# A change to a kernel

A Trainium2 kernel in raw Bass. Each change is traced through the code before it is run; then its result is given, and at the end why.

## The inputs

From the reference program:

~~~python
D_MODEL = 1024
BATCH = 1
SEQ = 1024
DEPTH = 1
CHUNK = 64
HEAD_DIM = 64
NORM_EPS = 1e-6
SB_HEADS = 4
SB_BLOCK = 128
SWA_HEADS = 4
SWA_KV_HEADS = 2
SWA_GROUP = SWA_HEADS // SWA_KV_HEADS
SWA_WINDOW = 128
SWA_WINDOW_CHUNKS = SWA_WINDOW // CHUNK
GLA_HEADS = 4
GLA_DK = 64
GLA_DV = 128
GLA_GATE_RANK = 16
GLA_GATE_TAU = 16.0
SB_W = SB_HEADS * HEAD_DIM
SWA_QW = SWA_HEADS * HEAD_DIM
SWA_KVW = SWA_KV_HEADS * HEAD_DIM
GLA_KW = GLA_HEADS * GLA_DK
GLA_VW = GLA_HEADS * GLA_DV
MIX_W = SB_W + SWA_QW + GLA_VW
IN_SPLITS = (SB_W, SB_W, SB_W, SWA_QW, SWA_KVW, SWA_KVW, GLA_KW, GLA_KW, GLA_VW, GLA_VW, GLA_GATE_RANK)
IN_W = sum(IN_SPLITS)
PEER_HEADS = 8
PEER_KEYS = 128
PEER_EXPERTS = PEER_KEYS * PEER_KEYS
PEER_DQ = 256
PEER_TOPK = 16
PEER_TOKEN_BLOCK = 128
kernel_name = "hybrid_sb_swa_gla_peer_trunk"
F32 = jnp.float32
_drawn_inputs = setup_inputs
def setup_inputs(seed: int = 0) -> dict:
    key = jax.random.key(seed)
    ks = jax.random.split(key, 20)
    n = jax.random.normal
    L, D = DEPTH, D_MODEL
    return {
        "x": n(ks[0], (BATCH, SEQ, D), F32),
        "c": n(ks[1], (BATCH, D), F32),
        "w_ada": n(ks[2], (L, D, 6 * D), F32) * (0.3 * D ** -0.5),
        "b_ada": n(ks[3], (L, 6 * D), F32) * 0.01,
        "g_norm_mix": 1.0 + 0.02 * n(ks[4], (L, D), F32),
        "w_in": n(ks[5], (L, D, IN_W), F32) * D ** -0.5,
        "g_q": 1.0 + 0.02 * n(ks[6], (L, HEAD_DIM), F32),
        "g_k": 1.0 + 0.02 * n(ks[7], (L, HEAD_DIM), F32),
        "sinks": 0.5 * n(ks[8], (L, SWA_HEADS), F32),
        "w_gla_a": n(ks[9], (L, GLA_GATE_RANK, GLA_KW), F32) * GLA_GATE_RANK ** -0.5,
        "b_gla_a": 0.01 * n(ks[10], (L, GLA_KW), F32),
        "g_mix_out": 1.0 + 0.02 * n(ks[11], (L, MIX_W), F32),
        "w_out": n(ks[12], (L, MIX_W, D), F32) * MIX_W ** -0.5,
        "g_norm_ffn": 1.0 + 0.02 * n(ks[13], (L, D), F32),
        "w_peer_q": n(ks[14], (L, D, PEER_HEADS * PEER_DQ), F32) * D ** -0.5,
        "peer_keys": n(ks[15], (L, 2, PEER_KEYS, PEER_DQ // 2), F32) * (PEER_DQ // 2) ** -0.5,
        "peer_u": n(ks[16], (L, PEER_EXPERTS, D), F32) * D ** -0.5,
        "peer_v": n(ks[17], (L, PEER_EXPERTS, D), F32),
    }
def setup_inputs(seed=0):
    import zlib
    import numpy as np
    out = dict(_drawn_inputs(seed))
    spreads = {}
    factors = {'b_ada': 3.414,
     'g_norm_mix': 6.988,
     'g_q': 8.0,
     'g_k': 8.0,
     'sinks': 8.0,
     'w_gla_a': 3.623,
     'b_gla_a': 64.0,
     'g_mix_out': 21.594,
     'g_norm_ffn': 26.198}
    for name, (base, spread) in spreads.items():
        noise = np.random.default_rng([zlib.crc32(name.encode()), seed]).standard_normal(out[name].shape)
        drawn = base * np.exp(spread * noise) if base else spread * noise
        out[name] = __import__('jax').numpy.asarray(drawn.astype(out[name].dtype))
    for name, factor in factors.items():
        out[name] = (out[name] * factor).astype(out[name].dtype)
    return out
~~~

## The kernel

This version passes the check below. Parts that the changes do not touch are left out, as marked.

~~~python
from contextlib import ExitStack
import numpy as np
import concourse.bass as bass
from concourse import mybir
F32 = mybir.dt.float32
F32R = mybir.dt.float32r
U32 = mybir.dt.uint32
ALU = mybir.AluOpType
ACT = mybir.ActivationFunctionType
AX = mybir.AxisListType
P = 128
T = 1024
NT = T // P
D = 1024
KD = D // P
HALF = 512
EPS = 1e-6
HD = 64
H = 4
DV = 128
CHUNK = 64
RANK = 16
TAU = 16.0
PH = 8
KEYS = 128
TOPK = 16
NEG = -1.0e30
SOFT_LINEAR = 30.0
NFM = 8
TMW = 256
NTM = 7
TM_SBV, TM_SWQ, TM_SWK, TM_SWV, TM_GV, TM_GG = 0, 256, 512, 640, 768, 1280
QKG = 6
SWA_ORDER = (0, 2, 1, 3)
NA = 4
NB_TILES = NT - NA
TA = NA * P
TBD = NB_TILES * P
PICKS = P * NA
class Steps:
    def __init__(self, eng, sem):
        self.eng, self.sem, self.n = eng, sem, 0
# ... lines 43 to 56 left out
def allocators(nc, ctx):
    def sb(name, shape, dt=F32):
        return ctx.enter_context(nc.sbuf_tensor(name, shape, dt))
    def ps(name, shape, dt=F32):
        return ctx.enter_context(nc.psum_tensor(name, shape, dt))
    def sem(name):
        TAKEN.append(nc.alloc_semaphore(name))
        return TAKEN[-1]
    return sb, ps, sem
class Norm:
    def __init__(self, nc, ctx, k, src, which, hi, lo, tag):
        sb, ps, sem = allocators(nc, ctx)
        self.nc, self.k, self.src, self.which, self.hi, self.lo = nc, k, src, which, hi, lo
        self.x = sb(tag + "x", [P, 4, D])
        self.square = sb(tag + "square", [P, D])
        self.ssq = sb(tag + "ssq", [P, NT])
        self.std = sb(tag + "std", [P, NT])
        self.rstd = sb(tag + "rstd", [P, NT])
        self.eps = sb(tag + "eps", [P, 1])
        self.xn = sb(tag + "xn", [P, 2, D])
        self.full = sb(tag + "full", [P, 2, KD, P])
        self.turned = ps(tag + "turned", [P, 2, KD, P])
        self.x_in = [sem(tag + f"x_in{b}") for b in range(4)]
        (self.ssq_ready, self.std_ready, self.rstd_ready, self.normed, self.turned_ready, self.full_ready,
         self.hi_ready, self.lo_ready, self.eps_ready) = map(
            sem, [tag + n for n in ("ssq_ready", "std_ready", "rstd_ready", "normed", "turned_ready", "full_ready",
                                    "hi_ready", "lo_ready", "eps_ready")])
    def columns(self, parts, n):
        per = NT // len(parts)
        return parts[n // per][:, :, n % per * P:(n % per + 1) * P]
    def load(self, sp, n):
        if n >= 4:
            sp.wait_ge(self.normed, n - 3)
        sp.dma_start(self.x[:, n % 4], self.src[n * P:(n + 1) * P, :]).then_inc(self.x_in[n % 4], 16)
    def deviation(self, act, n):
        act.wait_ge(self.x_in[n % 4], 16 * (n // 4 + 1))
        if n == 0:
            act.wait_ge(self.eps_ready, 1)
        self.nc.scalar.activation(self.square[:], self.x[:, n % 4], ACT.Square,
                                  accum_out=self.ssq[:, n:n + 1]).then_inc(self.ssq_ready, 1)
        act.wait_ge(self.ssq_ready, n + 1)
        self.nc.scalar.activation(self.std[:, n:n + 1], self.ssq[:, n:n + 1], ACT.Sqrt, bias=self.eps[:, 0:1],
                                  scale=1.0 / D).then_inc(self.std_ready, 1)
    def split_high(self, act, n):
        act.wait_ge(self.full_ready, n + 1)
        self.nc.scalar.activation(self.columns(self.hi, n), self.full[:, n % 2], ACT.Copy).then_inc(self.hi_ready, 1)
    def prepare(self, dve):
        self.nc.vector.memset(self.eps[:], EPS).then_inc(self.eps_ready, 1)
    def normalise(self, dve, n):
        dve.wait_ge(self.std_ready, n + 1)
        dve.wait_ge(self.x_in[n % 4], 16 * (n // 4 + 1))
        self.nc.vector.reciprocal(self.rstd[:, n:n + 1], self.std[:, n:n + 1]).then_inc(self.rstd_ready, 1)
        dve.wait_ge(self.rstd_ready, n + 1)
        if n >= 2:
            dve.wait_ge(self.turned_ready, n - 1)
        self.nc.vector.tensor_scalar(self.xn[:, n % 2], self.x[:, n % 4], self.rstd[:, n:n + 1], None,
                                     ALU.mult).then_inc(self.normed, 1)
    def modulate(self, dve, n):
        dve.wait_ge(self.turned_ready, n + 1)
        if n >= 2:
            dve.wait_ge(self.lo_ready, n - 1)
        for j in range(KD):
            last = self.nc.vector.tensor_scalar(self.full[:, n % 2, j], self.turned[:, n % 2, j],
                                                self.k.scale[:, self.which, j:j + 1],
                                                self.k.shift[:, self.which, j:j + 1], ALU.mult, ALU.add)
        last.then_inc(self.full_ready, 1)
    def split_low(self, pool, n):
        pool.wait_ge(self.hi_ready, n + 1)
        self.nc.gpsimd.tensor_tensor(self.columns(self.lo, n), self.full[:, n % 2],
                                     self.columns(self.hi, n).bitcast(F32), ALU.subtract).then_inc(self.lo_ready, 1)
    def turn(self, pe, n):
        pe.wait_ge(self.normed, n + 1)
        if n >= 2:
            pe.wait_ge(self.full_ready, n - 1)
        for j in range(KD):
            mm = self.nc.tensor.transpose(self.turned[:, n % 2, j], self.xn[:, n % 2, j * P:(j + 1) * P],
                                          self.k.ident[:])
        mm.then_inc(self.turned_ready, 1)
    def on_scalar(self, act):
        self.deviation(act, 0)
        self.deviation(act, 1)
        for n in range(NT):
            if n + 2 < NT:
                self.deviation(act, n + 2)
            self.split_high(act, n)
    def on_vector(self, dve):
        self.normalise(dve, 0)
        self.normalise(dve, 1)
        for n in range(NT):
            self.modulate(dve, n)
            if n + 2 < NT:
                self.normalise(dve, n + 2)
# ... lines 149 to 177 stand in the diff
        norm = Norm(nc, ctx, k, d["x"], 0, (hi,), (lo,), "n1_")
        HJ = KD // 2
        BUF = 4
        c_raw = sb("c_raw", [P, KD])
        c_sig = sb("c_sig", [P, KD])
        c_act = k.c_act
        c_rep = sb("c_rep", [P, KD, P])
        b_col, g_col = k.b_col, k.g_col
        w = sb("w_ada_half", [P, BUF, KD, HALF])
        masked = sb("ada_masked", [P, HJ, P])
        column = sb("ada_column", [P, HJ])
        row = ps("mod_row", [P, BUF, HALF])
        w_in = [sem(f"ada_w_in{b}") for b in range(BUF)]
        const_in, c_in, small_in, c_sig_ready, c_ready, row_ready, row_taken, vec = map(sem, (
# ... lines 192 to 194 left out
        with nc.Block() as block:
            @block.sync
            def _(sp):
                def load_half(i):
                    m, h = halves[i]
                    src = d["w_ada"][:, m * D + h * HALF:m * D + (h + 1) * HALF].rearrange("(k p) n -> p k n", p=P)
                    sp.dma_start(w[:, i % BUF], src).then_inc(w_in[i % BUF], 16)
                sp.dma_start(c_raw[:], d["c_col"]).then_inc(c_in, 16)
                load_half(0)
                for dst, name in constants:
                    sp.dma_start(dst[:], d[name]).then_inc(const_in, 16)
                for dst, name in ((b_col, "b_ada_col"), (g_col, "g_norm_col")):
                    sp.dma_start(dst[:], d[name]).then_inc(small_in, 16)
                for which, dst in enumerate((k.gate1, k.gate2)):
                    sp.dma_start(dst[:], d["b_gate_rep"][:, which]).then_inc(small_in, 16)
# ... lines 210 to 216 left out
            def _(act):
                act.wait_ge(c_in, 16)
                nc.scalar.activation(c_sig[:], c_raw[:], ACT.Sigmoid).then_inc(c_sig_ready, 1)
                norm.on_scalar(act)
            @block.gpsimd
            def _(pool):
                norm.on_gpsimd(pool)
# ... lines 224 to 273 left out
def project_in(nc, k, d, hi, lo, fm, tm, lr_wide):
    with ExitStack() as ctx:
        sb, ps, sem = allocators(nc, ctx)
        raw = sb("w_in_raw", [P, 2, KD * TMW])
        whi = sb("w_in_hi", [P, 2, KD * TMW], F32R)
        wlo = sb("w_in_lo", [P, KD * TMW], F32R)
        out = ps("w_in_out", [P, 2, 2048])
        HJ = KD // 2
        BUFS = 4
# ... lines 283 to 292 left out
        hi_ready, lo_ready, done, evacuated = map(
            sem, ("w_in_hi_ready", "w_in_lo_ready", "w_in_done", "w_in_evacuated"))
# ... lines 295 to 313 left out
        with nc.Block() as block:
# ... lines 315 to 333 left out
            def _(act):
                for n, (kind, j, wide) in enumerate(jobs):
                    act.wait_ge(w_arrived[n % 2], 16 * (n // 2 + 1))
                    if n >= 2:
                        act.wait_ge(done, n - 1)
                    nc.scalar.activation(whi[:, n % 2, 0:KD * wide], raw[:, n % 2, 0:KD * wide],
                                         ACT.Copy).then_inc(hi_ready, 1)
                    if n >= 1:
                        evacuate(act, n - 1, 0)
                evacuate(act, len(jobs) - 1, 0)
# ... lines 344 to 389 left out
            def _(pe):
# ... lines 391 to 403 left out
                for n, (kind, j, wide) in enumerate(jobs):
# ... lines 405 to 411 left out
                    if kind == "tm":
                        for t in range(NT):
                            at = slice(t * P, (t + 1) * P)
                            low_weights_last = [(hi, wh), (lo, wh)] * KD + [(hi, wl)] * KD
                            for i, (a, b) in enumerate(low_weights_last):
                                if t == 0 and i == 2 * KD:
                                    pe.wait_ge(lo_ready, n + 1)
                                kk = i // 2 if i < 2 * KD else i - 2 * KD
                                mm = nc.tensor.matmul(out[:, n % 2, t * TMW:(t + 1) * TMW], a[:, kk, at], b[:, kk],
                                                      start=i == 0, stop=i == 3 * KD - 1)
                    else:
                        for s in range(2):
                            at = slice(s * HALF, (s + 1) * HALF)
                            for i, (a, b) in enumerate([(wh, hi), (wh, lo)] * KD + [(wl, hi)] * KD):
                                if s == 0 and i == 2 * KD:
                                    pe.wait_ge(lo_ready, n + 1)
                                kk = i // 2 if i < 2 * KD else i - 2 * KD
# ... lines 429 to 433 left out
def stick_breaking(nc, k, d, fm, tm, o, w_out):
    units = [(h, j) for h in range(H) for j in range(NT - 1, -1, -1)]
# ... lines 436 to 443 left out
    with ExitStack() as ctx:
        sb, ps, sem = allocators(nc, ctx)
# ... lines 446 to 449 left out
        square = sb("sb_square", [P, 2, D - H * HD])
        head_square = sb("sb_head_square", [P, NT, HD])
        ssq = sb("sb_ssq", [P, NT, 3 * H])
        std = sb("sb_std", [P, NT, 3 * H])
        rstd = sb("sb_rstd", [P, NT, 3 * H])
        eps = sb("sb_eps", [P, 1])
        z = ps("sb_z", [P, DEPTH, T])
        out = ps("sb_out", [P, 2, HALF])
        q_scaled, z_ready, capped, e_ready, l_ready, p_ready, run_ready, logw_ready, w_ready, pv_done, o_out, vec, \
            squared, summed, rooted, rstd_ready, head_summed, head_rooted, scaled, eps_ready = \
            map(sem, ("q_scaled", "z_ready", "capped", "e_ready", "l_ready", "p_ready", "run_ready", "logw_ready",
                      "w_ready", "pv_done", "o_out", "sb_vec", "sb_squared", "sb_summed", "sb_rooted", "sb_rstd_ready",
                      "sb_head_summed", "sb_head_rooted", "sb_scaled", "sb_eps_ready"))
# ... lines 463 to 469 stand in the diff
                    h, j = units[u]
                    rows = slice((h % 2) * HD, (h % 2 + 1) * HD)
                    if u >= DEPTH:
                        pe.wait_ge(w_ready, u - DEPTH + 1)
                    for a, b in banks(j):
                        mm = nc.tensor.matmul(z[:, u % DEPTH, a:b], fm[rows, 2 + h // 2, j * P:(j + 1) * P],
                                              fm[rows, h // 2, a:b], start=True, stop=False, skip_group_check=True)
                    mm.then_inc(z_ready, 1)
                def log_weights(u):
                    h, j = units[u]
                    pe.wait_ge(p_ready, u + 1)
                    for a, b in banks(j):
                        nc.tensor.matmul(z[:, u % DEPTH, a:b], k.neg_tri[:], sp_sb[:, u % 2, a:b], start=False,
# ... lines 483 to 511 left out
            def _(dve):
                s = Steps(dve, vec)
                nc.vector.memset(eps[:], EPS).then_inc(eps_ready, 1)
# ... lines 515 to 654 left out
        sb, ps, sem = allocators(nc, ctx)
        bias = sb("sw_bias", [P, H, W2])
# ... lines 657 to 666 left out
        raw = ps("sw_raw", [P, H, W2])
        turned = ps("sw_turned", [P, 2 * H, P])
# ... lines 669 to 681 left out
            def _(sp):
                sp.dma_start(bias[:], d["swa_bias"]).then_inc(sw_in, 16)
                sp.dma_start(sinks[:], d["sinks_rep"]).then_inc(sw_in, 16)
                sp.dma_start(k.mix_gain[:], d["g_mix_rep"]).then_inc(gain_in, 16)
            @block.gpsimd
            def _(pool):
                pool.wait_ge(gain_in, 16)
                pool.wait_ge(sig_ready, 1)
                for t in range(NT):
                    part = tm[:, t, TM_GG:TM_GG + H * DV]
                    nc.gpsimd.tensor_tensor(part, part, sig[:, t], ALU.mult).then_inc(silu_ready, 1)
                    pool.wait_ge(silu_ready, t + 1)
                    nc.gpsimd.tensor_tensor(part, part, k.mix_gain[:, D - H * DV:D], ALU.mult)
# ... lines 695 to 766 left out
                def turn(m):
                    pe.wait_ge(e_ready, m + 1)
                    if m >= 1:
                        pe.wait_ge(pt_ready, m)
                    for _, half in window(m):
                        for c in range(H):
                            mm = nc.tensor.transpose(turned[:, half * H + c], logit[:, m % 2, c, half * P:(half + 1) * P],
                                                     k.ident[:])
                    mm.then_inc(turned_ready, 1)
# ... lines 776 to 792 left out
def gated_linear(nc, k, d, fm, tm, lr, o):
    NC = T // CHUNK
    with ExitStack() as ctx:
        sb, ps, sem = allocators(nc, ctx)
# ... lines 797 to 812 left out
        ssq = sb("gl_ssq", [P, NT, QKG])
        rstd = sb("gl_rstd", [P, NT, QKG])
        eps = sb("gl_eps", [P, 1])
# ... lines 816 to 829 left out
        with nc.Block() as block:
            @block.sync
            def _(sp):
                for dst, name in ((wa, "w_gla_a"), (ba, "b_gla_col"), (fresh, "chunk_fresh"), (near, "gla_near"),
                                  (gains, "qk_gain_rep")):
                    sp.dma_start(dst[:], d[name]).then_inc(gl_in, 16)
# ... lines 836 to 897 left out
                def prepare(m):
                    update(2 * m)
                    if m < NT - 1:
                        update(2 * m + 1)
                    scores(m)
# ... lines 903 to 934 left out
            def _(dve):
# ... lines 936 to 944 left out
                for g in range(2):
                    dve.wait_ge(soft_ready, g + 1)
                    s.link(nc.vector.scalar_tensor_tensor(pre[:, g], soft[:, g], -1.0, pre[:, g], ALU.mult, ALU.min))
                    nc.vector.tensor_tensor_scan(cum[:, g], fresh[:], pre[:, g], 0.0, ALU.mult,
                                                 ALU.add).then_inc(cum_ready, 1)
                for g in range(2):
# ... lines 951 to 954 left out
                    ends = by_chunk[:, g, :, CHUNK - 1:CHUNK].to_broadcast([P, NC, CHUNK])
                    nc.vector.tensor_tensor(pre[:, g].rearrange("p (n c) -> p n c", c=CHUNK), ends, by_chunk[:, g],
                                            ALU.subtract).then_inc(diff_ready, 1)
                for t in range(NT):
                    dve.wait_ge(square_ready, t + 1)
                    nc.vector.tensor_reduce(ssq[:, t], square[:, t % 2], AX.X, ALU.add).then_inc(ssq_ready, 1)
# ... lines 961 to 963 left out
                def advance(n):
# ... lines 965 to 967 left out
                    for g in range(2):
                        for r in range(2):
                            rows = slice(r * HD, (r + 1) * HD)
                            new = upd[rows, n % 2, g, r * DV:(r + 1) * DV]
                            if n == 0:
                                last = nc.vector.tensor_copy(state[rows, 1, g], new)
                            else:
                                last = nc.vector.scalar_tensor_tensor(state[rows, n + 1, g], state[rows, n, g],
                                                                      decay[rows, g, n:n + 1], new, ALU.mult, ALU.add)
                    last.then_inc(state_ready, 1)
                for m in range(NT):
                    if m == 1:
                        dve.wait_ge(std_ready, 1)
                        nc.vector.reciprocal(rstd[:], ssq[:]).then_inc(rstd_ready, 1)
                    advance(2 * m)
                    if m < NT - 1:
                        advance(2 * m + 1)
                    dve.wait_ge(score_ready, m + 1)
                    if m >= 2:
# ... lines 987 to 1101 stand in the diff
AFTER_HEADS = 8
ROUTED = PH * PER_HEAD + AFTER_HEADS
assert ROUTED + STEPS * PER_STEP == KEYS
class Ahead:
    def __init__(self, nc, ctx, d, hi, lo, acts, tag, base):
        sb, ps, sem = allocators(nc, ctx)
        self.nc, self.src, self.hi, self.lo, self.acts, self.base = nc, d["peer_u"], hi, lo, acts, base
        self.u = sb(tag + "u", [P, 2, KD, P])
        self.uhi = sb(tag + "uhi", [P, 2, KD, P], F32R)
        self.ulo = sb(tag + "ulo", [P, 2, KD, P], F32R)
        self.out = sb(tag + "act", [P, 2, TA])
        self.ps = ps(tag + "dots", [P, 2, TA])
        self.u_in = [sem(tag + "u_in0"), sem(tag + "u_in1")]
        self.stored = [sem(tag + "stored0"), sem(tag + "stored1")]
        self.uhi_ready, self.ulo_ready, self.dots_ready, self.gelu_ready = (
            sem(tag + n) for n in ("uhi_ready", "ulo_ready", "dots_ready", "gelu_ready"))
    def load(self, sp, n, c):
        at = n + self.base
        src = self.src[at] if isinstance(n, int) else self.src[bass.ds(at, 1)].rearrange("a p k i -> (a p) k i")
        sp.dma_start(self.u[:, c], src).then_inc(self.u_in[c], 16)
# ... lines 1122 to 1124 left out
    def load_and_store(self, sp, n, c, more):
# ... lines 1126 to 1129 left out
        at = n + self.base
        dst = self.acts[at] if isinstance(n, int) else self.acts[bass.ds(at, 1)].rearrange("a i t -> (a i) t")
        sp.dma_start(dst, self.out[:, c]).then_inc(self.stored[c], 16)
    def stores_done(self, sp, count):
        for c in range(2):
            sp.wait_ge(self.stored[c], 16 * count // 2)
    def split_high(self, act, n, c, turn, first):
        act.wait_ge(self.u_in[c], 16 * turn + 16)
        if not first:
            act.wait_ge(self.dots_ready, n - 1)
        self.nc.scalar.activation(self.uhi[:, c], self.u[:, c], ACT.Copy).then_inc(self.uhi_ready, 1)
    def split_low(self, eng, n, c, first):
        eng.wait_ge(self.uhi_ready, n + 1)
        if not first:
            eng.wait_ge(self.dots_ready, n - 1)
        eng.tensor_tensor(self.ulo[:, c], self.u[:, c], self.uhi[:, c].bitcast(F32),
                          ALU.subtract).then_inc(self.ulo_ready, 1)
    def dots(self, pe, n, c, first):
# ... lines 1148 to 1150 left out
        for kk in range(KD):
            for b in (self.hi, self.lo):
                self.nc.tensor.matmul(self.ps[:, c], self.uhi[:, c, kk], b[:, kk],
                                      start=kk == 0 and b is self.hi, stop=False)
        pe.wait_ge(self.ulo_ready, n + 1)
        for kk in range(KD):
            mm = self.nc.tensor.matmul(self.ps[:, c], self.ulo[:, c, kk], self.hi[:, kk],
                                       start=False, stop=kk == KD - 1)
        mm.then_inc(self.dots_ready, 1)
    def gelu(self, act, n, c, turn, first):
        act.wait_ge(self.dots_ready, n + 1)
        if not first:
            act.wait_ge(self.stored[c], 16 * turn)
        self.nc.scalar.activation(self.out[:, c], self.ps[:, c], ACT.Gelu).then_inc(self.gelu_ready, 1)
class RouteInputs:
    def __init__(self, nc, ctx, d):
# ... lines 1167 to 1173 stand in the diff
        sp.dma_start(self.iota[:], self.d["iota_rep"][:, 0:TOPK]).then_inc(self.const_in, 16)
def route(nc, k, d, hi, lo, first_T, second_T, gate_T, sparse, acts, inputs):
    ROWS = 3
    SHORT = 4
    WIDE = ROWS * TOPK
    CAND = WIDE + (TOPK - ROWS) * SHORT
    assert all((a + 1) * (b + 1) > TOPK for a in range(ROWS, TOPK) for b in range(SHORT, TOPK))
    LOWEST = -3.0e38
    with ExitStack() as ctx:
        sb, ps, sem = allocators(nc, ctx)
        first_key, second_key, gate = (sb(n, [P, NT, P]) for n in ("first_key", "second_key", "pick_gate"))
        ahead = Ahead(nc, ctx, d, hi[0], lo[0], acts, "ra_", 0)
        expert = sb("ro_expert", [P, NA, P])
        raw, keys, iota, w_in, const_in = inputs.raw, inputs.keys, inputs.iota, inputs.w_in, inputs.const_in
        whi = sb("ro_whi", [P, 2, KD, P], F32R)
        wlo = sb("ro_wlo", [P, 2, KD, P], F32R)
# ... lines 1190 to 1200 left out
        half = sb("ro_half", [P, 2, NT, TOPK])
# ... lines 1202 to 1209 left out
        hi_ready, lo_ready, q_ready, qT_ready, s_ready, score_ready, score_used, shifted_ready, \
            exp_ready, vec = map(sem, ("ro_hi_ready", "ro_lo_ready", "ro_q_ready", "ro_qT_ready",
                                       "ro_s_ready", "ro_score_ready", "ro_score_used", "ro_shifted_ready",
                                       "ro_exp_ready", "ro_vec"))
        turned_ready, copied, picked = sem("ro_turned_ready"), sem("ro_copied"), sem("ro_picked")
# ... lines 1215 to 1444 left out
TB = 64
NB = TBD // TB
TG = 8
def gate_matrix(nc, d, hi, lo, first_T, second_T, gate_T, scratch, acts):
    with ExitStack() as ctx:
        sb, ps, sem = allocators(nc, ctx)
# ... lines 1451 to 1456 left out
        stored = [sem("gm_stored0"), sem("gm_stored1")]
        iota_in, a_hot_ready, prod_ready, placed, b_gated = map(sem, (
            "gm_iota_in", "gm_a_hot_ready", "gm_prod_ready", "gm_placed", "gm_b_gated"))
        GPB = TB // TG
# ... lines 1461 to 1483 left out
            def _(pool):
                def block_pair(step, first):
                    for g in range(GPI):
                        for c in lows_at(g):
                            ahead.split_low(pool, PER_STEP * step + c, c % 2, first and c < 2)
                block_pair(0, True)
                with pool.Fori(1, STEPS) as step:
                    block_pair(step, False)
# ... lines 1492 to 1557 left out
def experts(nc, k, d, hi, lo, total, scratch, acts, sparse, x1, result):
# ... lines 1559 to 1561 left out
    HELD = NY // 2
    PER = PICKS // ST
    assert PER == RING
    with ExitStack() as ctx:
        sb, ps, sem = allocators(nc, ctx)
# ... lines 1567 to 1574 left out
        whi = sb("ex_whi", [P, 2, 2, TBD], F32R)
        wlo = sb("ex_wlo", [P, 2, 2, TBD], F32R)
# ... lines 1577 to 1584 left out
        gated, result_ready, stored = map(sem, ("ex_gated", "ex_result_ready", "ex_stored"))
# ... lines 1586 to 1590 left out
        rows = d["peer_v"].rearrange("a i d -> (a i) d")
        places = acts[:].rearrange("a i t -> (a i t)").unsqueeze(1)
        picks, weights, gates = (a[:].rearrange("p q t -> p (q t)") for a in (sparse.place, pick, sparse.gate))
        which = sparse.row[:].rearrange("p q t -> p (q t)")
# ... lines 1595 to 1604 left out
        with nc.Block() as block:
# ... lines 1606 to 1733 left out
            def _(dve):
# ... lines 1735 to 1762 left out
                def add_row(s, i, first):
# ... lines 1764 to 1771 left out
                    nc.vector.scalar_tensor_tensor(total[:, t], ring[:, i], weights[:, bass.ds(PER * s + i, 1)],
                                                   total[:, t], ALU.mult, ALU.add).then_inc(row_added, 1)
                nc.vector.memset(total[:, 0:NA], 0.0).then_inc(zeroed, 1)
# ... lines 1775 to 1797 left out
                def finish(t):
                    if t in range(NA, NA + HELD // 2):
                        for half in range(2):
                            at = slice(half * HALF, (half + 1) * HALF)
                            last = nc.vector.tensor_tensor(total[:, t, at], held[:, 2 * (t - NA) + half],
                                                           k.gate2[:, at], ALU.mult)
                    else:
                        last = nc.vector.tensor_tensor(total[:, t], total[:, t], k.gate2[:], ALU.mult)
                    last.then_inc(gated, 1)
                    dve.wait_ge(gated, t + 1)
                    dve.wait_ge(x1_in[t], 16)
                    nc.vector.tensor_tensor(total[:, t], total[:, t], ring[:, t], ALU.add).then_inc(result_ready, 1)
                dve.wait_ge(y_added, HELD * (ST - 1))
                dve.wait_ge(row_added, PICKS)
                for t in range(NT):
                    if t < HELD:
                        add(ST - 1, t, False)
                    if t == NA:
                        dve.wait_ge(held_ready, HELD * ST)
                        dve.wait_ge(y_added, HELD * ST)
                    finish(t)
class Kept:
# ... lines 1820 to 1826 stand in the diff
        self.gate = sb("sp_gate", [P, P, NA])
def trunk(nc, d, out):
    TAKEN.clear()
    x1 = nc.dram_tensor("x1_scratch", [T, D], F32)
    gates = nc.dram_tensor("gate_scratch", [NB, P, KEYS, TB], F32)
    acts = nc.dram_tensor("act_scratch", [KEYS, P, TA], F32)
    with ExitStack() as ctx:
        sb, ps, sem = allocators(nc, ctx)
        k = Kept()
        k.ident = sb("ident", [P, P])
# ... lines 1837 to 1878 stand in the diff
    def rep(a, shape):
        return np.ascontiguousarray(np.broadcast_to(a, shape))
    def col(a):
        return np.ascontiguousarray(np.asarray(a).reshape(-1, P).T)
    x = {n: np.asarray(a) for n, a in inputs.items()}
    order = np.array(SWA_ORDER)
    w_in = x["w_in"][0]
    cuts = np.cumsum([0, 256, 256, 256, 256, 128, 128, 256, 256, 512, 512, RANK])
    sb_q, sb_k, sb_v, sw_q, sw_k, sw_v, gl_q, gl_k, gl_v, gl_g, gl_r = (
        w_in[:, a:b] for a, b in zip(cuts[:-1], cuts[1:]))
    sw_q = sw_q.reshape(D, H, HD)[:, order].reshape(D, H * HD)
    def blocks(w, wide):
        return np.ascontiguousarray(w.reshape(KD, P, -1, wide).transpose(2, 1, 0, 3).reshape(-1, P, KD * wide))
# ... lines 1892 to 1897 left out
    bias = np.where(((chunk_gap == 0) | (chunk_gap == 1))[:, None, :], -slopes[None, :, None] * dist[:, None, :], NEG)
# ... lines 1899 to 1936 left out
~~~

## The check

Each version is built for the chip and then run in the instruction-level simulator with its race detector on. The run must end, and the outputs must be finite and agree with the reference within bounds. A version can fail by a data race, a semaphore race, a deadlock, NaN or inf, wrong values, a read of memory that it has not written, or a refusal by the build. The simulator fills memory that was never written with NaN and refuses most reads of bytes that still belong to an earlier tile.

## Change 1, to the kernel above

~~~diff
--- before.py
+++ after.py
@@ -149,29 +149,6 @@
     def on_gpsimd(self, pool):
         for n in range(NT):
             self.split_low(pool, n)
-def modulated_norm(nc, k, src, which, hi, lo, tag, load_ahead):
-    with ExitStack() as ctx:
-        norm = Norm(nc, ctx, k, src, which, hi, lo, tag)
-        with nc.Block() as block:
-            @block.sync
-            def _(sp):
-                for n in range(NT):
-                    norm.load(sp, n)
-                load_ahead(sp)
-            @block.scalar
-            def _(act):
-                norm.on_scalar(act)
-            @block.vector
-            def _(dve):
-                norm.prepare(dve)
-                norm.on_vector(dve)
-            @block.gpsimd
-            def _(pool):
-                norm.on_gpsimd(pool)
-            @block.tensor
-            def _(pe):
-                for n in range(NT):
-                    norm.turn(pe, n)
 def adaln_and_norm(nc, k, d, constants, hi, lo):
     with ExitStack() as ctx:
         sb, ps, sem = allocators(nc, ctx)
@@ -463,7 +440,7 @@
         with nc.Block() as block:
             @block.sync
             def _(sp):
-                w_out.load(sp, 0)
+                w_out.load(sp, 0, w_out.first[0])
             @block.tensor
             def _(pe):
                 def scores(u):
@@ -987,115 +964,202 @@
                         dve.wait_ge(out_ready, m - 1)
                     nc.vector.copy_predicated(att[:, m % 2], near[:].unsqueeze(1).unsqueeze(1).to_broadcast([P, 2, 2, P]),
                                               scores_in[m % 2]).then_inc(att_ready, 1)
+def split_in_place(nc, ctx, name, shape, side="left"):
+    start = nc.sbuf_base
+    raw = ctx.enter_context(nc.sbuf_tensor(name, shape, F32, side=side))
+    low = nc.alloc_sbuf_tensor_at(name + "_low", shape, F32R, offset=nc.sbuf_top if side == "right" else start)
+    return raw, low
 class OutWeights:
-    def __init__(self, d, raw, arrived):
-        self.d, self.raw, self.arrived = d, raw, arrived
-    def load(self, sp, half):
-        sp.dma_start(self.raw[:], self.d["w_out"][:, half * HALF:(half + 1) * HALF]
-                     .rearrange("(k p) n -> p k n", p=P)).then_inc(self.arrived, 16)
-def project_out(nc, k, d, o, w_out, x1):
+    def __init__(self, d, first, arrived):
+        self.d, self.first, self.arrived = d, first, arrived
+    def load(self, sp, half, dst):
+        sp.dma_start(dst[:], self.d["w_out"][:, half * HALF:(half + 1) * HALF]
+                     .rearrange("(k p) n -> p k n", p=P)).then_inc(self.arrived[half], 16)
+def project_out_and_norm(nc, k, d, o, w_out, x1, his, los, load_ahead):
     with ExitStack() as ctx:
         sb, ps, sem = allocators(nc, ctx)
-        full = sb("po_full", [P, 2, KD, P])
-        hi = sb("po_hi", [P, KD, T], F32R)
-        lo = sb("po_lo", [P, KD, T], F32R)
-        raw, w_in = w_out.raw, w_out.arrived
+        SLOTS = 3
+        PIECES = 4
+        KQ = KD // PIECES
+        hi = sb("po_hi", [P, 2, KD, P], F32R)
+        lo = sb("po_lo", [P, 2, KD, P], F32R)
+        second, second_low = split_in_place(nc, ctx, "po_w_second", [P, KD, HALF])
+        raw, wlo = (w_out.first[0], second), (w_out.first[1], second_low)
         whi = sb("po_whi", [P, 2, KD, HALF], F32R)
-        wlo = sb("po_wlo", [P, 2, KD, HALF], F32R)
-        x = sb("po_x", [P, 2, HALF])
-        gated = sb("po_gated", [P, 2, HALF])
+        x = sb("po_x", [P, SLOTS, D])
+        ssq, std, rstd = (sb("po_" + n, [P, NT]) for n in ("ssq", "std", "rstd"))
+        eps = sb("po_eps", [P, 1])
         turned = ps("po_turned", [P, 2, KD, P])
         y = ps("po_y", [P, 2, HALF])
-        x_in = [sem("po_x_in0"), sem("po_x_in1")]
-        stored = [sem("po_stored0"), sem("po_stored1")]
-        turned_ready, full_ready, hi_ready, lo_ready, whi_ready, wlo_ready, y_ready, gated_ready, x1_ready \
-            = map(sem, ("po_turned_ready", "po_full_ready", "po_hi_ready", "po_lo_ready",
-                               "po_whi_ready", "po_wlo_ready", "po_y_ready", "po_gated_ready", "po_x1_ready"))
-        units = [(s, t) for s in range(2) for t in range(NT)]
-        def rows(a, s, t):
-            return a[t * P:(t + 1) * P, s * HALF:(s + 1) * HALF]
+        turned2 = ps("po_turned2", [P, KD, P])
+        x_in = [sem(f"po_x_in{b}") for b in range(SLOTS)]
+        turned_ready, hi_ready, lo_ready, whi_ready, wlo_ready, y_ready, gated_ready, x1_ready, stored, \
+            ssq_ready, std_ready, rstd_ready, normed, turned2_ready, full_ready, hi2_ready, lo2_ready, eps_ready \
+            = map(sem, ("po_turned_ready", "po_hi_ready", "po_lo_ready", "po_whi_ready", "po_wlo_ready", "po_y_ready",
+                        "po_gated_ready", "po_x1_ready", "po_stored", "n2_ssq_ready", "n2_std_ready", "n2_rstd_ready",
+                        "n2_normed", "n2_turned_ready", "n2_full_ready", "n2_hi_ready", "n2_lo_ready", "n2_eps_ready"))
+        units = [(s, 2 * p + b) for p in range(NT // 2) for s in range(2) for b in range(2)]
+        ends = [units.index((1, t)) for t in range(NT)]
+        def rows(a, t):
+            return a[t * P:(t + 1) * P, :]
+        def columns(parts, t):
+            return parts[t // NA][:, :, t % NA * P:(t % NA + 1) * P]
+        def slot(t):
+            return x[:, t % SLOTS]
+        def blocks(t):
+            return x[:, t % SLOTS].rearrange("p (k c) -> p k c", k=KD)
         with nc.Block() as block:
             @block.sync
             def _(sp):
-                for n, (s, t) in enumerate(units):
-                    if n == 2:
-                        sp.wait_ge(wlo_ready, 1)
-                        w_out.load(sp, 1)
-                    if n >= 2:
-                        sp.wait_ge(stored[n % 2], n // 2 * 16)
-                    sp.dma_start(x[:, n % 2], rows(d["x"], s, t)).then_inc(x_in[n % 2], 16)
+                w_out.load(sp, 1, raw[1])
+                for t in range(NT):
+                    if t >= SLOTS:
+                        sp.wait_ge(lo2_ready, t - SLOTS + 1)
+                    sp.dma_start(slot(t), rows(d["x"], t)).then_inc(x_in[t % SLOTS], 16)
+                load_ahead(sp)
             @block.gpsimd
             def _(pool):
-                for n, (s, t) in enumerate(units):
-                    pool.wait_ge(x1_ready, n + 1)
-                    pool.dma_start(rows(x1, s, t), x[:, n % 2]).then_inc(stored[n % 2], 16)
-                for b in range(2):
-                    pool.wait_ge(stored[b], 16 * len(units) // 2)
+                def store(t):
+                    pool.wait_ge(x1_ready, ends[t] + 1)
+                    pool.dma_start(rows(x1, t), o[:, t]).then_inc(stored, 16)
+                def split_low(t):
+                    pool.wait_ge(hi2_ready, t + 1)
+                    nc.gpsimd.tensor_tensor(columns(los, t), blocks(t), columns(his, t).bitcast(F32),
+                                            ALU.subtract).then_inc(lo2_ready, 1)
+                for p in range(0, NT, 2):
+                    store(p)
+                    store(p + 1)
+                    split_low(p)
+                    split_low(p + 1)
+                pool.wait_ge(stored, 16 * NT)
             @block.scalar
             def _(act):
-                def split_w(s):
-                    act.wait_ge(w_in, 16 * (s + 1))
-                    nc.scalar.activation(whi[:, s], raw[:], ACT.Copy).then_inc(whi_ready, 1)
-                split_w(0)
-                for n in range(NT):
-                    if n == NT - 2:
-                        split_w(1)
-                    act.wait_ge(turned_ready, n + 1)
-                    if n >= 2:
-                        act.wait_ge(lo_ready, n - 1)
-                    nc.scalar.activation(full[:, n % 2], turned[:, n % 2], ACT.Copy).then_inc(full_ready, 1)
-                    act.wait_ge(full_ready, n + 1)
-                    nc.scalar.activation(hi[:, :, n * P:(n + 1) * P], full[:, n % 2], ACT.Copy).then_inc(hi_ready, 1)
+                def split_w(s, q):
+                    if q == 0:
+                        act.wait_ge(w_out.arrived[s], 16)
+                    at = slice(q * KQ, (q + 1) * KQ)
+                    nc.scalar.activation(whi[:, s, at], raw[s][:, at], ACT.Copy).then_inc(whi_ready, 1)
+                def split_high(t):
+                    act.wait_ge(turned_ready, t + 1)
+                    if t >= 2:
+                        act.wait_ge(y_ready, ends[t - 2] + 1)
+                    nc.scalar.activation(hi[:, t % 2], turned[:, t % 2], ACT.Copy).then_inc(hi_ready, 1)
+                def deviation(t):
+                    act.wait_ge(x1_ready, ends[t] + 1)
+                    nc.scalar.activation(slot(t), o[:, t], ACT.Square, accum_out=ssq[:, t:t + 1]).then_inc(ssq_ready, 1)
+                    act.wait_ge(ssq_ready, t + 1)
+                    nc.scalar.activation(std[:, t:t + 1], ssq[:, t:t + 1], ACT.Sqrt, bias=eps[:, 0:1],
+                                         scale=1.0 / D).then_inc(std_ready, 1)
+                def modulated_high(t):
+                    act.wait_ge(full_ready, t + 1)
+                    nc.scalar.activation(columns(his, t), blocks(t), ACT.Copy).then_inc(hi2_ready, 1)
+                split_w(0, 0)
+                split_high(0)
+                for q in range(1, PIECES):
+                    split_w(0, q)
+                split_high(1)
+                for q in range(PIECES):
+                    split_w(1, q)
+                act.wait_ge(eps_ready, 1)
+                for p in range(0, NT, 2):
+                    if p:
+                        modulated_high(p - 2)
+                        modulated_high(p - 1)
+                    for t in (p, p + 1):
+                        if t + 2 < NT:
+                            split_high(t + 2)
+                        deviation(t)
+                modulated_high(NT - 2)
+                modulated_high(NT - 1)
             @block.vector
             def _(dve):
-                def split_w(s):
-                    dve.wait_ge(whi_ready, s + 1)
-                    nc.vector.tensor_tensor(wlo[:, s], raw[:], whi[:, s].bitcast(F32), ALU.subtract).then_inc(wlo_ready, 1)
+                def split_w(s, q):
+                    dve.wait_ge(whi_ready, PIECES * s + q + 1)
+                    at = slice(q * KQ, (q + 1) * KQ)
+                    nc.vector.tensor_tensor(wlo[s][:, at], raw[s][:, at], whi[:, s, at].bitcast(F32),
+                                            ALU.subtract).then_inc(wlo_ready, 1)
+                def split_low(t):
+                    dve.wait_ge(hi_ready, t + 1)
+                    if t >= 2:
+                        dve.wait_ge(y_ready, ends[t - 2] + 1)
+                    nc.vector.tensor_tensor(lo[:, t % 2], turned[:, t % 2], hi[:, t % 2].bitcast(F32),
+                                            ALU.subtract).then_inc(lo_ready, 1)
                 def residual(n):
                     s, t = units[n]
+                    at = slice(s * HALF, (s + 1) * HALF)
                     dve.wait_ge(y_ready, n + 1)
-                    nc.vector.tensor_tensor(gated[:, n % 2], y[:, n % 2], k.gate1[:, s * HALF:(s + 1) * HALF],
-                                            ALU.mult).then_inc(gated_ready, 1)
+                    nc.vector.tensor_tensor(o[:, t, at], y[:, n % 2], k.gate1[:, at], ALU.mult).then_inc(gated_ready, 1)
                     dve.wait_ge(gated_ready, n + 1)
-                    dve.wait_ge(x_in[n % 2], 16 * (n // 2 + 1))
-                    nc.vector.tensor_tensor(x[:, n % 2], x[:, n % 2], gated[:, n % 2], ALU.add).then_inc(x1_ready, 1)
-                split_w(0)
-                for n in range(NT):
-                    dve.wait_ge(hi_ready, n + 1)
-                    at = slice(n * P, (n + 1) * P)
-                    nc.vector.tensor_tensor(lo[:, :, at], full[:, n % 2], hi[:, :, at].bitcast(F32),
-                                            ALU.subtract).then_inc(lo_ready, 1)
-                    if n >= 2:
-                        residual(n - 2)
-                split_w(1)
-                residual(NT - 2)
-                residual(NT - 1)
-                for n in range(NT, 2 * NT):
-                    residual(n)
+                    dve.wait_ge(x_in[t % SLOTS], 16 * (t // SLOTS + 1))
+                    nc.vector.tensor_tensor(o[:, t, at], o[:, t, at], x[:, t % SLOTS, at], ALU.add).then_inc(x1_ready, 1)
+                def normalise(t):
+                    dve.wait_ge(std_ready, t + 1)
+                    nc.vector.reciprocal(rstd[:, t:t + 1], std[:, t:t + 1]).then_inc(rstd_ready, 1)
+                    dve.wait_ge(rstd_ready, t + 1)
+                    nc.vector.tensor_scalar(slot(t), o[:, t], rstd[:, t:t + 1], None, ALU.mult).then_inc(normed, 1)
+                def modulate(t):
+                    dve.wait_ge(turned2_ready, t + 1)
+                    for j in range(KD):
+                        last = nc.vector.tensor_scalar(blocks(t)[:, j], turned2[:, j], k.scale[:, 1, j:j + 1],
+                                                       k.shift[:, 1, j:j + 1], ALU.mult, ALU.add)
+                    last.then_inc(full_ready, 1)
+                nc.vector.memset(eps[:], EPS).then_inc(eps_ready, 1)
+                split_w(0, 0)
+                split_low(0)
+                for q in range(1, PIECES):
+                    split_w(0, q)
+                split_low(1)
+                for q in range(PIECES):
+                    split_w(1, q)
+                for p in range(0, NT, 2):
+                    for b in range(2):
+                        residual(2 * p + b)
+                        if p:
+                            modulate(p - 2 + b)
+                    for b in range(2):
+                        residual(2 * p + 2 + b)
+                        if p + b + 2 < NT:
+                            split_low(p + b + 2)
+                        normalise(p + b)
+                modulate(NT - 2)
+                modulate(NT - 1)
             @block.tensor
             def _(pe):
-                def turn(n):
-                    if n >= 2:
-                        pe.wait_ge(full_ready, n - 1)
+                def turn(t):
+                    if t >= 2:
+                        pe.wait_ge(lo_ready, t - 1)
                     for j in range(KD):
-                        mm = nc.tensor.transpose(turned[:, n % 2, j], o[:, n, j * P:(j + 1) * P], k.ident[:])
+                        mm = nc.tensor.transpose(turned[:, t % 2, j], o[:, t, j * P:(j + 1) * P], k.ident[:])
                     mm.then_inc(turned_ready, 1)
+                def turn_normed(t):
+                    pe.wait_ge(normed, t + 1)
+                    if t:
+                        pe.wait_ge(full_ready, t)
+                    for j in range(KD):
+                        mm = nc.tensor.transpose(turned2[:, j], slot(t)[:, j * P:(j + 1) * P], k.ident[:])
+                    mm.then_inc(turned2_ready, 1)
                 turn(0)
                 turn(1)
                 for n, (s, t) in enumerate(units):
-                    if n < NT:
-                        pe.wait_ge(lo_ready, n + 1)
-                    if t == 0:
-                        pe.wait_ge(wlo_ready, s + 1)
+                    if s == 0:
+                        pe.wait_ge(lo_ready, t + 1)
                     if n >= 2:
                         pe.wait_ge(gated_ready, n - 1)
                     for kk in range(KD):
-                        for a, b in ((hi, whi), (hi, wlo), (lo, whi)):
-                            mm = nc.tensor.matmul(y[:, n % 2], a[:, kk, t * P:(t + 1) * P], b[:, s, kk],
-                                                  start=kk == 0 and a is hi and b is whi, stop=kk == KD - 1 and a is lo)
+                        if t == 0 and kk % KQ == 0:
+                            pe.wait_ge(wlo_ready, PIECES * s + kk // KQ + 1)
+                        for a, b in ((hi, whi[:, s]), (hi, wlo[s]), (lo, whi[:, s])):
+                            mm = nc.tensor.matmul(y[:, n % 2], a[:, t % 2, kk], b[:, kk],
+                                                  start=kk == 0 and a is hi and b is not wlo[s],
+                                                  stop=kk == KD - 1 and a is lo)
                     mm.then_inc(y_ready, 1)
-                    if n + 2 < NT:
-                        turn(n + 2)
+                    if s == 0:
+                        if t + 2 < NT:
+                            turn(t + 2)
+                        if t >= 2:
+                            turn_normed(t - 2)
+                turn_normed(NT - 2)
+                turn_normed(NT - 1)
 PER_HEAD = 6
 PER_STEP = 18
 STEPS = 4
@@ -1167,7 +1231,7 @@
         sb, ps, sem = allocators(nc, ctx)
         self.d = d
         self.raw, self.keys, self.iota = sb("ro_raw", [P, 2, KD, P]), sb("ro_keys", [P, 2, KEYS]), sb("ro_iota", [P, TOPK])
-        self.w_in, self.const_in = sem("ro_w_in"), sem("ro_const_in")
+        self.w_in, self.const_in = nc.alloc_semaphore("ro_w_in"), nc.alloc_semaphore("ro_const_in")
     def load(self, sp):
         sp.dma_start(self.raw[:], self.d["w_peer_q"][0]).then_inc(self.w_in, 16)
         sp.dma_start(self.keys[:], self.d["peer_keys_T"]).then_inc(self.const_in, 16)
@@ -1820,7 +1884,8 @@
     pass
 class Sparse:
     def __init__(self, nc, ctx):
-        sb = allocators(nc, ctx)[0]
+        def sb(name, shape, dt=F32):
+            return ctx.enter_context(nc.sbuf_tensor(name, shape, dt, side="right"))
         self.token = sb("sp_token", [P, NA])
         self.row = sb("sp_row", [P, P, NA], U32)
         self.place = sb("sp_place", [P, P, NA], U32)
@@ -1837,42 +1902,45 @@
         k.shift, k.scale = sb("shift", [P, 2, KD]), sb("scale", [P, 2, KD])
         k.gate2 = sb("gate2", [P, D])
         with ExitStack() as mix:
-            sbm = allocators(nc, mix)[0]
+            def sbm(name, shape, dt=F32):
+                return mix.enter_context(nc.sbuf_tensor(name, shape, dt, side="right"))
             k.gate1 = sbm("gate1", [P, D])
             k.c_act, k.b_col, k.g_col = sbm("c_act", [P, KD]), sbm("b_col", [P, 6, KD]), sbm("g_col", [P, 2, KD])
             names = ("ident", "neg_tri", "neg_ones", "sb_far", "sb_near")
-            k.neg_tri, k.neg_ones, k.sb_far, k.sb_near = (sbm(n, [P, P]) for n in names[1:])
-            constants = tuple(zip((k.ident, k.neg_tri, k.neg_ones, k.sb_far, k.sb_near), names))
             with ExitStack() as parts:
+                sbp = allocators(nc, parts)[0]
+                k.neg_tri, k.neg_ones, k.sb_far, k.sb_near = (sbp(n, [P, P]) for n in names[1:])
+                constants = tuple(zip((k.ident, k.neg_tri, k.neg_ones, k.sb_far, k.sb_near), names))
                 with ExitStack() as normed:
                     hi, lo = (normed.enter_context(nc.sbuf_tensor(n, [P, KD, T], F32R, side="right"))
                               for n in ("h_hi", "h_lo"))
                     adaln_and_norm(nc, k, d, constants, hi, lo)
-                    sbp = allocators(nc, parts)[0]
                     fm = sbp("fm", [P, NFM, T])
                     tm = sbp("tm", [P, NT, NTM * TMW])
                     lr = sbp("lr", [P, T])
                     project_in(nc, k, d, hi, lo, fm, tm, lr)
-                o = mix.enter_context(nc.sbuf_tensor("mix_out", [P, NT, D], F32, side="right"))
+                o = sbm("mix_out", [P, NT, D])
                 gated_linear(nc, k, d, fm, tm, lr[0:RANK], o)
                 k.mix_gain = sbp("mix_gain", [P, D])
-                w_out = OutWeights(d, mix.enter_context(nc.sbuf_tensor("w_out_half", [P, KD, HALF], F32, side="right")),
-                                   sem("w_out_arrived"))
+                w_out = OutWeights(d, split_in_place(nc, mix, "w_out_first", [P, KD, HALF], "right"), [sem(f"w_out_arrived{s}") for s in range(2)])
                 sliding_window(nc, k, d, tm, o)
                 stick_breaking(nc, k, d, fm, tm, o, w_out)
-            project_out(nc, k, d, o, w_out, x1)
+            hi_b, lo_b = sb("h2_hi_b", [P, KD, TBD], F32R), sb("h2_lo_b", [P, KD, TBD], F32R)
+            picks = ctx.enter_context(ExitStack())
+            sbp = allocators(nc, picks)[0]
+            hi_a, lo_a = sbp("h2_hi_a", [P, KD, TA], F32R), sbp("h2_lo_a", [P, KD, TA], F32R)
+            routing = picks.enter_context(ExitStack())
+            first = RouteInputs(nc, routing, d)
+            project_out_and_norm(nc, k, d, o, w_out, x1, (hi_a, hi_b), (lo_a, lo_b), first.load)
         recycle(nc)
         sparse = Sparse(nc, ctx)
-        hi_b, lo_b = sb("h2_hi_b", [P, KD, TBD], F32R), sb("h2_lo_b", [P, KD, TBD], F32R)
-        with ExitStack() as picks:
-            sbp = allocators(nc, picks)[0]
-            hi_a, lo_a = sbp("h2_hi_a", [P, KD, TA], F32R), sbp("h2_lo_a", [P, KD, TA], F32R)
-            first_T, second_T, gate_T = (sbp(n, [P, TBD]) for n in ("first_T", "second_T", "gate_T"))
-            with ExitStack() as routing:
-                first = RouteInputs(nc, routing, d)
-                modulated_norm(nc, k, x1, 1, (hi_a, hi_b), (lo_a, lo_b), "n2_", first.load)
-                route(nc, k, d, (hi_a, hi_b), (lo_a, lo_b), first_T, second_T, gate_T, sparse, acts, first)
-            gate_matrix(nc, d, hi_a, lo_a, first_T, second_T, gate_T, gates, acts)
+        picked = picks.enter_context(ExitStack())
+        first_T, second_T, gate_T = (picked.enter_context(nc.sbuf_tensor(n, [P, TBD], F32, side="right"))
+                                     for n in ("first_T", "second_T", "gate_T"))
+        route(nc, k, d, (hi_a, hi_b), (lo_a, lo_b), first_T, second_T, gate_T, sparse, acts, first)
+        routing.close()
+        gate_matrix(nc, d, hi_a, lo_a, first_T, second_T, gate_T, gates, acts)
+        picks.close()
         total = sb("total", [P, NT, D])
         experts(nc, k, d, hi_b, lo_b, total, gates, acts, sparse, x1, out)
 def _layout(inputs):
~~~

### Trace

1. Hunks in order.
- `modulated_norm` goes; class `Norm` stays for `adaln_and_norm`.
- `stick_breaking` calls `w_out.load(sp, 0, w_out.first[0])`.
- `split_in_place` makes an F32 tensor and an F32R alias. `OutWeights` gets two semaphores. `project_out_and_norm` fuses the output projection with the second norm: SBUF `hi`, `lo`, `whi`, three-slot `x`; PSUM `turned`, `y`, `turned2`; 21 semaphores.
- `RouteInputs` takes its two semaphores outside `TAKEN`.
- `Sparse` moves to the right side.
- `trunk` moves tensors between sides and allocates h2 and the route inputs before the projection.

2. Are the side stacks last-in first-out? Right: gate1, c_act, b_col, g_col, then h_hi/h_lo (freed with `normed`), mix_out, w_out_first; all go when `mix` ends. Sparse follows, then first_T, second_T, gate_T. Left: ident, shift, scale, gate2, then `parts`, freed before hi_b/lo_b; then hi_a/lo_a, `routing`, and the po tensors. `routing.close()` frees the top of the left side, and `picks.close()` frees picked (right), then hi_a/lo_a. `total` comes after that. Every free takes the top of its own side.

3. Space in the fused stage, in bytes per partition.
- Right: 4096+32+192+64+32768+16384 = 53536.
- Left: 512+64+64+4096 = 4736; the four h2 tensors 65536; route inputs 8192+1024+64 = 9280; po_hi and po_lo 16384; second 16384; whi 32768; x 12288; statistics about 128. The sum is 157504.
- Total 211040. The Trainium skill's SBUF page gives about 208 KiB usable, about 212,800, so about 1,800 bytes remain. It fits narrowly; small builder constants are not shown. Other stages mostly move the same tensors between sides, and the large `n2_` buffers vanish.

4. PSUM: `turned` is 2×4 KiB, four banks; `y` two; `turned2` two. Eight exactly. Each half of `turned` and each `y` buffer begins on a bank boundary.

5. Does the alias name the right bytes? On the left `start` is taken before allocation, and all earlier sizes are multiples of 32. On the right, `nc.sbuf_top` is read after allocation, which is the new tensor's start. DVE computes `wlo[s][:, at] = raw[s][:, at] - whi`, same index in and out, one element ahead of none, after `whi_ready`, so the ACT read of raw is over. tensor_tensor has no 2-port mode, so the split-halves overlap hazard does not arise. PE reads the F32R name, written only by DVE with F32R output.

6. Weight counts. ACT pieces: s=0 q=0..3, then s=1; DVE waits `PIECES * s + q + 1`, 1 to 8 in the same order. PE at t=0 waits wlo 1,2,3,4 at kk=0,2,4,6 and 5..8 for s=1. The start flag: `b is not wlo[s]` is false for the stored object, so start holds only for the first matmul of kk=0, and stop only for the last. DVE issues split_w(1,*) before residual(0); those need only the DMA and ACT, and ACT's split_high(1) needs turn(1), issued before any unit.

7. Units: (0,0),(0,1),(1,0),(1,1),(0,2),... so ends = 2,3,6,7,10,11,14,15. First trip, DVE: residual 0,1,2, split_low(2), normalise(0), residual 3, split_low(3), normalise(1). ACT: split_high(2) waits turned 3 (turn(2) after unit 0) and y 3. Unit 2 needs gated 1. Then deviation(0) waits x1_ready 3, given by residual(2), ahead of normalise(0) on DVE. split_high(3) waits y 4; unit 3 needs gated 2. No cycle.

8. Can the three slots lock up? residual(5) is tile 3, slot 0, needing x_in[0]=32, whose load waits lo2_ready 1. That needs split_low(0) on Pool, behind store(0) and store(1) only (x1 3 and 4), then hi2 1 from ACT after deviation(1), then full 1. DVE issues modulate(0) after residual(4), before residual(5). modulate(0) needs turned2 1, which PE issues after unit 4, with normed 1 done. The chain closes without residual(5).

9. Middle and last. Tile 5 needs lo2 3: modulate(2) sits between residual(8) and residual(9). Unit 8 waits lo_ready 5; split_low(4) follows residual(6), and split_high(4) waits y 7 plus modulated_high(1), both earlier. turn_normed(2) needs normed 3, full 2. Tile 7 needs lo2 5: modulate(4) precedes residual(13). The tail turn_normed(6) needs normed 7, full 6: modulate(5) follows residual(13). turn_normed(7) needs full 7, which modulate(6) gives after turned2 7. It ends.

10. Slot reuse by tile t: DMA writes; DVE adds; ACT's Square overwrites after x1_ready ends[t]+1; DVE normalise overwrites after std_ready; PE reads after normed; DVE modulate overwrites after turned2_ready; ACT reads after full_ready; Pool reads after hi2_ready; the reload waits lo2_ready. One unbroken chain covering every earlier reader.

11. `o[:, t]` is overwritten by residual while PE once read it for the transpose. turn(t) precedes unit (0,t) on PE and residual waits y_ready; s=1 columns were read by the same turn. The add waits gated_ready. normalise reads `o` after std_ready, which follows x1_ready, so the DVE read-after-write has its semaphore. Stores read o and Pool ends with `stored` 128, before the right side is reused by Sparse.

12. `hi`/`lo` reuse waits y_ready ends[t-2]+1, the last matmul on that tile. `turned` refill waits lo_ready t-1, after both ACT and DVE reads, which are ordered by hi_ready. `y[n % 2]` waits gated n-1. `turned2` waits full t. No bank meets two engines. DVE operations have at most one PSUM input; Pool touches SBUF only.

13. Semaphores. Each x_in slot has one DMA in flight. `stored` is waited only at its total. The two weight loads use separate semaphores. The route inputs load at the block's end and may be in flight through `recycle(nc)`; keeping their semaphores out of `TAKEN` keeps their counts out of its list. The body of recycle is left out. The raw, keys and iota bytes stay allocated until `routing.close()`.

14. Values: turned is split directly from fp32 PSUM, same numbers. Columns index `parts[t // NA]`, four tiles each of 512 columns, as before. eps is waited for before the first Sqrt. Scale and shift use index 1, matching the old `which`.

15. Weighing: no fault found. The riskiest new access is the reload of slot t%3, closed by `sp.wait_ge(lo2_ready, t - SLOTS + 1)`. Residual risks are the margin of about 1,800 bytes, the unseen recycle and the alias allocation. The forecast is a pass.

Verdict before the run: it passes the check (chance of passing: 82 in 100).

### Result

The version passed the check. It also gave the right result on a Trainium2 chip.

## Why change 1 passed

A near version failed with a semaphore race:

~~~text
SemaphoreRace: Activation (I-5116) waits for semaphore $165 w_out_arrived >= 16, which can be met by SP (I-3831) (incremented it to 16) and also by SP (I-5061) (incremented it to 32): on hardware the wait may pass after either.
~~~

From that version to this one:

~~~diff
--- before.py
+++ after.py
@@ -975,5 +975,5 @@
     def load(self, sp, half, dst):
         sp.dma_start(dst[:], self.d["w_out"][:, half * HALF:(half + 1) * HALF]
-                     .rearrange("(k p) n -> p k n", p=P)).then_inc(self.arrived, 16)
+                     .rearrange("(k p) n -> p k n", p=P)).then_inc(self.arrived[half], 16)
 def project_out_and_norm(nc, k, d, o, w_out, x1, his, los, load_ahead):
     with ExitStack() as ctx:
@@ -1037,5 +1037,5 @@
                 def split_w(s, q):
                     if q == 0:
-                        act.wait_ge(w_out.arrived, 16 * (s + 1))
+                        act.wait_ge(w_out.arrived[s], 16)
                     at = slice(q * KQ, (q + 1) * KQ)
                     nc.scalar.activation(whi[:, s, at], raw[s][:, at], ACT.Copy).then_inc(whi_ready, 1)
@@ -1923,5 +1923,5 @@
                 gated_linear(nc, k, d, fm, tm, lr[0:RANK], o)
                 k.mix_gain = sbp("mix_gain", [P, D])
-                w_out = OutWeights(d, split_in_place(nc, mix, "w_out_first", [P, KD, HALF], "right"), sem("w_out_arrived"))
+                w_out = OutWeights(d, split_in_place(nc, mix, "w_out_first", [P, KD, HALF], "right"), [sem(f"w_out_arrived{s}") for s in range(2)])
                 sliding_window(nc, k, d, tm, o)
                 stick_breaking(nc, k, d, fm, tm, o, w_out)
~~~

The easiest place to break was the early load of the second half of `w_out`. The kernel before the change used one raw buffer and one arrival semaphore for both halves, and `sp.wait_ge(wlo_ready, 1)` held the second load back until the first half had arrived and been split. The change removes that wait: `w_out.load(sp, 1, raw[1])` opens the new block, while the load issued in `stick_breaking` may still be in flight.

The separate buffer `second` protects the bytes, but not the count. In the near version both loads incremented `w_out_arrived`. Its message says the Activation wait for 16 can be met by SP I-3831 (to 16) and also by SP I-5061 (to 32). The Trainium skill's DMA page gives the chip's reason: SDMA engines finish independently, so a later DMA's increments can fill an earlier one's count.

Here `.then_inc(self.arrived[half], 16)` and `act.wait_ge(w_out.arrived[s], 16)` give each half its own semaphore with one increment of 16, so only the matching load meets each wait. The rule comes from the message and that page.

Another new hazard, reuse of three `x` slots, is closed by `sp.wait_ge(lo2_ready, t - SLOTS + 1)`. `modulate` for the tile leaving a slot is issued on DVE before the residual that needs the new tile, so no cycle forms. The near version on a chip: not run.

The trace in hindsight. Step 13 decided the main risk with "The two weight loads use separate semaphores", though it neither quoted the lines nor noted that the removed `wlo_ready` wait had ordered the loads before. Steps 7 to 10 close the slot cycle and its reuse; recounted, `ends` is 2, 3, 6, 7, 10, 11, 14, 15, and the waits for tiles 3, 5 and 7 are lo2 1, 3 and 5. Step 3 recounts to 211040 bytes, about 1,800 below the usable space of about 212,800. It named small builder constants as not shown, and step 13 named the body of `recycle` as left out. The pass settles both for this build, as well as the placement of the aliases from `split_in_place`.

To carry over. When a change prefetches a second DMA by dropping the wait that held it behind the first, check that the two have separate completion semaphores as well as separate buffers; otherwise the wait for the first count can be met by either load.
